# A change to a kernel

A Trainium2 kernel in Tile. Each change is traced through the code before it is run; then its result is given, and at the end why.

## The reference

~~~python
import numpy as np
def setup_inputs():
    return {
        "x": np.random.randn(8192, 8192).astype(np.float32),
    }
def reference(x: np.ndarray) -> np.ndarray:
    a, b = np.split(x, 2, axis=-1)
    return a * (1 / (1 + np.exp(-b)))
import numpy as _np_drawn
_drawn = setup_inputs
def setup_inputs():
    _np_drawn.random.seed(32211537)
    return _drawn()
~~~

## The kernel

This version passes the check below.

~~~python
from contextlib import ExitStack
import concourse.bass as bass
import concourse.tile as tile
from concourse import mybir
from concourse._compat import with_exitstack
P = 128
R = 2
SLOTS = 2
class _Program:
    def __init__(self, nc, x, out):
        self.nc = nc
        fp32 = mybir.dt.float32
        n_rows, n_cols = x.shape
        self.half = n_cols // 2
        self.n_tiles = n_rows // (P * R)
        self.x = x.rearrange("(n p r) m -> n p (r m)", p=P, r=R)
        self.out = out.rearrange("(n p r) m -> n p (r m)", p=P, r=R)
        self.xs = [nc.alloc_sbuf_tensor(f"x_sb{s}", [P, R * n_cols], fp32).ap() for s in range(SLOTS)]
        self.os = [nc.alloc_sbuf_tensor(f"o_sb{s}", [P, R * self.half], fp32).ap() for s in range(SLOTS)]
        self.loaded = [nc.alloc_semaphore(f"loaded{s}") for s in range(SLOTS)]
        self.ready = [nc.alloc_semaphore(f"ready{s}") for s in range(SLOTS)]
        self.product = nc.alloc_semaphore("product")
        self.sigmoid = nc.alloc_semaphore("sigmoid")
        self.row = nc.alloc_semaphore("row")
        self.arrived = nc.alloc_semaphore("arrived")
        self.last = nc.alloc_semaphore("last")
        self.to_ready, self.stored = [0] * SLOTS, [0] * SLOTS
        self.products = self.sigmoids = self.lasts = 0
        self.done = {}
    def load(self, i, rows=slice(0, R), landed=None):
        s = i % SLOTS
        part = slice(rows.start * 2 * self.half, rows.stop * 2 * self.half)
        ins = self.nc.sync.dma_start(out=self.xs[s][:, part], in_=self.x[i][:, part])
        ins.then_inc(landed or self.loaded[s], 16)
        if i >= SLOTS:
            ins._wait_ge(self.product, self.done[i - SLOTS])
        return ins
    def work(self, i, pieces):
        nc, s = self.nc, i % SLOTS
        rows = self.xs[s].rearrange("p (r h m) -> p r h m", r=R, h=2)
        packed = self.os[s].rearrange("p (r m) -> p r m", r=R)
        waits = []
        for k, (r, c) in enumerate(pieces):
            if i == 0 and c.start == 0:
                self.nudge(r)
            b = rows[:, r, 1, c]
            sig = nc.scalar.activation(out=b, in_=b, func=mybir.ActivationFunctionType.Sigmoid)
            if k == 0:
                sig._wait_ge(self.loaded[s], 16 * (i // SLOTS + 1))
                self.to_ready[s] += 1 + self.stored[s]
                waits.append((self.ready[s], self.to_ready[s]))
                sig.then_inc(self.ready[s], 1)
                self.stored[s] = 0
            else:
                if i == 0 and r.start == 1 and c.start == 0:
                    sig._wait_ge(self.row, 16)
                self.sigmoids += 1
                waits.append((self.sigmoid, self.sigmoids))
                sig.then_inc(self.sigmoid, 1)
        for (r, c), wait in zip(pieces, waits):
            mul = nc.vector.tensor_mul(out=packed[:, r, c], in0=rows[:, r, 0, c], in1=rows[:, r, 1, c])
            mul._wait_ge(*wait)
            mul.then_inc(self.product, 1)
            self.products += 1
        self.done[i] = self.products
    def nudge(self, r):
        lo = r.start * 2 * self.half
        src, dst = self.xs[0][0:16, lo : lo + 8], self.out[0][0:16, lo // 2 : lo // 2 + 8]
        ins = self.nc.scalar.dma_start(out=dst, in_=src).then_inc(self.product, 16)
        ins._wait_ge(self.row if r.start else self.loaded[0], 16)
        self.products += 16
    def store(self, i, lo=0, hi=None, products=None):
        s, final = i % SLOTS, i == self.n_tiles - 1
        hi = R * self.half if hi is None else hi
        queue = self.nc.sync if final else self.nc.scalar
        ins = queue.dma_start(out=self.out[i][:, lo:hi], in_=self.os[s][:, lo:hi])
        ins._wait_ge(self.product, self.done[i] if products is None else products)
        if final:
            self.lasts += 16
            ins.then_inc(self.last, 16)
        else:
            self.stored[s] += 16
            ins.then_inc(self.ready[s], 16)
        return ins
    def trace(self):
        n, half = self.n_tiles, self.half
        whole = [(slice(0, R), slice(0, half))]
        cuts = (0, half // 4, half // 2, half)
        by_row = [(slice(0, 1), slice(0, half))] + [(slice(1, 2), slice(a, b)) for a, b in zip(cuts, cuts[1:])]
        fourths = [(slice(r, r + 1), slice(h * half // 2, (h + 1) * half // 2)) for r in range(R) for h in range(2)]
        self.load(0, slice(1, 2), self.row)
        self.load(1)
        for i in range(n):
            self.work(i, fourths if i == n - 1 else whole if i else by_row)
            if i + SLOTS < n:
                self.load(i + SLOTS)
            if i < n - 1:
                self.store(i)
        for k in range(4):
            self.store(n - 1, k * half // 2, (k + 1) * half // 2, self.products - 3 + k)
    def close(self):
        nc, s = self.nc, (self.n_tiles - 2) % SLOTS
        for engine in (nc.scalar, nc.vector, nc.sync):
            engine.drain().then_inc(self.arrived, 1)
        nc.gpsimd.wait_ge(self.arrived, 3)
        nc.gpsimd.wait_ge(self.ready[s], self.to_ready[s] + self.stored[s])
        ids = sorted(h.num for h in (*self.loaded, *self.ready, self.product, self.sigmoid, self.row, self.arrived))
        assert ids == list(range(ids[0], ids[-1] + 1)) and self.last.num not in ids
        nc.gpsimd.sem_clear(range(ids[0], ids[-1] + 1))
        nc.gpsimd.drain()
        nc.sync.wait_ge(self.last, self.lasts).then_inc(self.last, -self.lasts)
def _launch_early(nc):
    SP = mybir.EngineType.SP
    entry, body = (b.instructions for b in nc.main_func.blocks[:2])
    load = next(i for i in body if i.engine == SP and i.opcode == "DMACopy")
    assert not load.sync_info.on_wait
    body.remove(load)
    where = next(k for k, i in enumerate(entry) if i.engine == SP and i.opcode == "Drain")
    entry.insert(where, load)
@with_exitstack
def kernel_body(
    ctx: ExitStack,
    tc: tile.TileContext,
    x: bass.AP,
    out: bass.AP,
):
    nc = tc.nc
    prog = _Program(nc, x, out)
    tc.info.no_tile_sem_insts.add(prog.load(0, slice(0, 1)).ins.name)
    tc.close()
    tc.compile()
    _launch_early(nc)
    prog.trace()
    prog.close()
_INS = ['x']
_OUTS = [((8192, 4096), 'float32')]
def kernel(**inputs):
    import numpy as _np
    import concourse.bacc as _bacc
    import concourse.tile as _tile
    from concourse import mybir as _mybir
    from concourse.bass_utils import run_bass_kernel_spmd as _run
    nc = _bacc.Bacc("TRN2", target_bir_lowering=False, num_devices=1)
    arrays, args = {}, []
    for name in _INS:
        a = _np.ascontiguousarray(inputs[name])
        if a.dtype.kind in "iu":
            a = a.astype(_np.int64)
        arrays[f"in_{name}_dram"] = a
        args.append(nc.dram_tensor(f"in_{name}_dram", a.shape, _mybir.dt.from_np(a.dtype), kind="ExternalInput").ap())
    for i, (shape, dtype) in enumerate(_OUTS):
        dt = _mybir.dt.from_np(_np.dtype(dtype))
        args.append(nc.dram_tensor(f"out_{i}_dram", shape, dt, kind="ExternalOutput").ap())
    with _tile.TileContext(nc) as tc:
        kernel_body(tc, *args)
    r = _run(nc, [arrays], core_ids=[0])
    got = tuple(r.results[0][f"out_{i}_dram"] for i in range(len(_OUTS)))
    return got[0]
~~~

## The check

Each version is built for the chip and then run in the instruction-level simulator with its race detector on. The run must end, and the outputs must be finite and agree with the reference within bounds. A version can fail by a data race, a semaphore race, a deadlock, NaN or inf, wrong values, a read of memory that it has not written, or a refusal by the build. The simulator fills memory that was never written with NaN and refuses most reads of bytes that still belong to an earlier tile. Tile gives a tile its slot at its first write; tiles of one tag take their slots in the order in which the code first writes them, while other ready work may be reordered; a deadlock over slots is found when the kernel is built.

## Change 1, to the kernel above

~~~diff
--- before.py
+++ after.py
@@ -65,10 +65,10 @@
         self.done[i] = self.products
     def nudge(self, r):
         lo = r.start * 2 * self.half
-        src, dst = self.xs[0][0:16, lo : lo + 8], self.out[0][0:16, lo // 2 : lo // 2 + 8]
-        ins = self.nc.scalar.dma_start(out=dst, in_=src).then_inc(self.product, 16)
+        src, dst = self.xs[0][0:16, lo : lo + 8], self.out[1][0:16, lo // 2 : lo // 2 + 8]
+        ins = self.nc.scalar.dma_start(out=dst, in_=src).then_inc(self.ready[1], 16)
         ins._wait_ge(self.row if r.start else self.loaded[0], 16)
-        self.products += 16
+        self.stored[1] += 16
     def store(self, i, lo=0, hi=None, products=None):
         s, final = i % SLOTS, i == self.n_tiles - 1
         hi = R * self.half if hi is None else hi
~~~

### Trace

1. The diff has one region, inside `nudge`.
   - The destination moves from `self.out[0]` to `self.out[1]`, partitions 0:16, columns lo//2 to lo//2+8.
   - The completion increment of 16 moves from `product` to `ready[1]`.
   - The host counter moves from `self.products += 16` to `self.stored[1] += 16`. The source `self.xs[0][0:16, lo : lo + 8]` and the start wait are unchanged.

2. Trips: n_tiles = 8192/256 = 32, half = 4096. `nudge` runs only for i == 0 and c.start == 0, so twice: r.start 0 (lo = 0, out columns 0:8) and r.start 1 (lo = 8192, out columns 4096:4104). Each row of `out[1]` has 8192 columns and each row of `xs[0]` has 16384, so both are in bounds. The DMA copies fp32 from SBUF to DRAM on the ScalarE queue, with no cast, and is legal.

3. Counting on `ready[1]`: after `work(0)`, stored[1] = 32. In `work(1)`, `self.to_ready[s] += 1 + self.stored[s]` gives 33. The contributors at that point are the sigmoid (1) and the two nudges (16 each), exactly 33. Can another increment meet this wait early? The first `store(1)` waits for tile 1's product, which follows the wait, so it cannot. Afterwards stored[1] = 0, then `store(1)` makes it 16, and tile 3 waits for 50 = 33 + 1 + 16. The series stays exact up to tile 31.

4. Counting on `product`: tile 0 has four pieces in `by_row`, so done[0] = 4 instead of 36. done[1] = 5 and done[2] = 6. Tile 31 has four pieces, so products ends at 4 + 30 + 4 = 38, and the last stores wait for 35, 36, 37 and 38. Only VectorE now increments `product`, one per multiply, so no value is unreachable or ambiguous.

5. Does the new destination collide with the real output of tile 1? `store(1)` writes all of `out[1]` and waits for product >= 5. The fifth multiply waits for ready[1] >= 33, which needs both nudges' full increments. The Trainium skill's DMA page says a full increment means the data has landed, so the junk lands first and is overwritten. `out[0]` gets only its own store.

6. Does the nudge source collide with tile 0's compute? The nudges read x columns 0:8 and 8192:8200, the h = 0 halves. The sigmoid writes h = 1 in place, and the multiply only reads. The source bytes are loaded: the nudge waits for `loaded[0]` or `row` at 16. No conflict.

7. Who next overwrites those source bytes? `load(2)` uses s = 0 and writes all of `xs[0]` on the SP queue. Its only wait is `ins._wait_ge(self.product, self.done[i - SLOTS])`, now product >= 4. Do the four multiplies imply that the nudges have read? The multiplies wait for `ready[0]` >= 1 and `sigmoid` >= 1, 2, 3. Those come from ScalarE activations issued after the nudges, but a DMA's issue is not its completion; the same skill page says data movement finishes separately and only the completion semaphore gives an order.

8. Is there another path from nudge completion to `load(2)`? Nudge completion reaches only `ready[1]`, whose first waiter is the multiply of tile 1. That multiply is fifth on VectorE, and `load(2)` needs only the first four. SP's earlier instructions are the loads of tiles 0 and 1, with no wait on `ready[1]`. So the read of `xs[0][0:16, 0:8]` and of `xs[0][0:16, 8192:8200]` is unordered with the write by `load(2)`. Formerly the 36 included both nudges' 32, which closed this pair.

9. Later loads: `load(3)` writes `xs[1]` after product >= 5, not a nudge source. `load(4)` waits for 6, past the fifth multiply, hence ordered after the nudges. Only `load(2)` is exposed.

10. The close: GpSimd waits for `arrived` 3 and ready[0] at its full total. VectorE's drain follows tile 31's multiply, which waited for all of `ready[1]`, nudges included. The clear is ordered, and no hang appears.

11. Ranking: counts, liveness and values in usual timing hold, since the small nudges would normally finish long before the four multiplies. The missing order between the nudge reads and `load(2)` is structural, present on every schedule, and a race detector that follows semaphores should report it. The forecast is a data race on `x_sb0`.

Verdict before the run: it fails with a data race (chance of passing: 8 in 100).

### Result

The version failed with a data race.

~~~text
RaceCondition: Single-core race (core 0)
WRITE(x_sb0) without proper synchronization with prior op READ(x_sb0) that updates ready1 to 16, but this WRITE only waited on ready1 >= 0. Both are SDMA packets (numbered per (queue, engine) ring, over the whole run, in the order their producers registered them): prior is packets on HWDGE queue of Activation (qActDynamicHW) engines 0,1,2,3,4,5,6,7,8,9,10,11,12,13,14,15 (#0 on engine 0); current is packets on HWDGE queue of SP (qSPDynamicHW) engines 0,1,2,3,4,5,6,7,8,9,10,11,12,13,14,15 (#3 on engine 0): different DMA queues, and nothing but a waited semaphore orders packets across queues. Rem [cut]
Prior Instruction I-86 : ACT DMACopy wait:S[loaded0]>=16 out=[dt.float32@out_0_dram_set+1048576:[[8192, 16], [1, 8]]] in=[dt.float32@x_sb0_set:[[16384, 16], [1, 8]]] queue=qActDynamicHW mode=Copy oob_is_err=True cce_op=AluOpType.bypass single_packet=False ant_dge_precooked=True  update:S[ready1]+=16
Current Instruction I-96 :  SP DMACopy wait:S[product]>=4 out=[dt.float32@x_sb0_set:[[16384, 128], [1, 16384]]] in=[dt.float32@in_x_dram_set+4194304:[[16384, 128], [1, 16384]]] queue=qSPDynamicHW mode=Copy oob_is_err=True cce_op=AluOpType.bypass single_packet=False ant_dge_precooked=True  update:S[loaded0]+=16
~~~

## Trying a fix

Steps 7 and 8 found it: I-86, the first nudge, reads `x_sb0` and raises `ready1` to 16, while I-96, `load(2)`, waits only for `product` >= 4. `load(2)` must wait for the fifth multiply, whose `ready[1]` >= 33 covers both nudges and tile 1's sigmoid.

~~~diff
--- before.py
+++ after.py
@@ -34,5 +34,5 @@
         ins.then_inc(landed or self.loaded[s], 16)
         if i >= SLOTS:
-            ins._wait_ge(self.product, self.done[i - SLOTS])
+            ins._wait_ge(self.product, self.done[i - SLOTS] + (1 if i == SLOTS else 0))
         return ins
     def work(self, i, pieces):
~~~

`load(2)` now waits for `product` >= 5, and the fifth multiply waits for 33 = 32 + 1 on `ready[1]`, so both nudge reads precede the overwrite. No deadlock is expected: tile 1 needs `load(1)`, issued earlier on SP, and `store(0)` needs only 4. `load(3)` already waits for 5. No count or increment moves; the remaining risk is a second fault hidden by the first. Chance of passing: 93 in 100.

The patched version passed the check.

The run confirms that the wait for the fifth multiply closes the race with no second fault showing (not run on a chip). The cause says `load(2)` "must wait for the fifth multiply"; a direct wait for `ready[1]` >= 33 would order it too. So the patch cures the fault for the check but adds more order than needed: `load(2)` gives up its overlap with tile 1's multiply. Both parts of the change stay.

## Why change 1 failed

By the Trainium skill's DMA page, queues share the engines without an order between them; a reader's full completion count, awaited before the overwriting DMA is issued, gives one. In the passing kernel `done[0]` held both nudges' increments, so the refill's own wait supplied it.

A chip's output would likely be unharmed (not run): a late nudge only carries different bytes to `out[1]`, which `store(1)` overwrites after both nudges complete.

On a chip. Only the checker objects to this; by the code and the pages no harm to the result on a chip follows (not run).

The trace in hindsight. The forecast was right; steps 7 and 8 decided it. Step 7 is inexact in "issued after the nudges": the first activation, which raises `ready[0]`, is issued after the first nudge but before the second. The conclusion stands, as issue order proves no completion.

Step 11 gives a false reason: values hold in "usual timing", "since the small nudges would normally finish long before the four multiplies". By the code they hold on any timing, because, as step 5 found, `store(1)` overwrites the nudge bytes after both have landed. The patched version keeps the counts of steps 3 and 4 and raises only the wait of `load(2)`, from 4 to 5.

To carry over. When a DMA's completion increment moves to another semaphore, list the later writers of its source and the later readers and writers of its destination, and check that each is still ordered after it, as a rule by a wait, direct or through a chain, for that completion. Within one ring a later packet's write follows an earlier packet's read without a wait; across queues or engines no ring gives that order.
